# A change to a kernel

A Trainium2 kernel in raw Bass. Each change is traced through the code before it is run; then its result is given, and at the end why.

## The inputs

From the reference program:

~~~python
D_MODEL = 1024
BATCH = 1
SEQ = 256
DEPTH = 1
HEAD_DIM = 64
MOBA_HEADS = 8
SB_HEADS = 8
MOBA_WIDTH = MOBA_HEADS * HEAD_DIM
SB_WIDTH = SB_HEADS * HEAD_DIM
MOBA_BLOCK = 256
MOBA_TOPK = 3
MOBA_Q_CHUNK = 16
SB_Q_BLOCK = 128
MEM_TOKENS = 256
X_HEADS = 4
X_HEAD_DIM = 128
X_WIDTH = X_HEADS * X_HEAD_DIM
D_FF = 4 * D_MODEL
IN_COLS = 3 * MOBA_WIDTH + 3 * SB_WIDTH + 2 * D_MODEL
RMS_EPS = 1e-6
NEG = -1e30
kernel_name = "hybrid_moba_stickbreak_gated_block"
_drawn_inputs = setup_inputs
def setup_inputs(seed: int = 0) -> dict:
    key = jax.random.key(seed)
    ks = jax.random.split(key, 20)
    def w(k, shape, fan_in):
        return jax.random.normal(k, shape, jnp.float32) * (fan_in ** -0.5)
    def gain(k, shape):
        return 1.0 + 0.02 * jax.random.normal(k, shape, jnp.float32)
    L = DEPTH
    return {
        "x": jax.random.normal(ks[0], (BATCH, SEQ, D_MODEL), jnp.float32),
        "mem": jax.random.normal(ks[1], (BATCH, MEM_TOKENS, D_MODEL), jnp.float32),
        "g_mix": gain(ks[2], (L, D_MODEL)),
        "w_in": w(ks[3], (L, D_MODEL, IN_COLS), D_MODEL),
        "w_br_moba": w(ks[4], (L, MOBA_WIDTH, D_MODEL), MOBA_WIDTH),
        "w_br_sb": w(ks[5], (L, SB_WIDTH, D_MODEL), SB_WIDTH),
        "w_out": w(ks[6], (L, D_MODEL, D_MODEL), D_MODEL),
        "g_cross": gain(ks[7], (L, D_MODEL)),
        "g_mem": gain(ks[8], (L, D_MODEL)),
        "w_xq": w(ks[9], (L, D_MODEL, X_WIDTH), D_MODEL),
        "w_xkv": w(ks[10], (L, D_MODEL, 2 * X_WIDTH), D_MODEL),
        "w_xo": w(ks[11], (L, X_WIDTH, D_MODEL), X_WIDTH),
        "g_mlp": gain(ks[12], (L, D_MODEL)),
        "w_up": w(ks[13], (L, D_MODEL, D_FF), D_MODEL),
        "w_down": w(ks[14], (L, D_FF, D_MODEL), D_FF),
        "g_final": gain(ks[15], (D_MODEL,)),
    }
def setup_inputs(seed=0):
    import zlib
    import numpy as np
    out = dict(_drawn_inputs(seed))
    spreads = {}
    factors = {'g_mix': 5.273, 'g_cross': 8.0, 'g_mem': 8.0, 'g_mlp': 9.989, 'g_final': 8.056}
    for name, (base, spread) in spreads.items():
        noise = np.random.default_rng([zlib.crc32(name.encode()), seed]).standard_normal(out[name].shape)
        drawn = base * np.exp(spread * noise) if base else spread * noise
        out[name] = __import__('jax').numpy.asarray(drawn.astype(out[name].dtype))
    for name, factor in factors.items():
        out[name] = (out[name] * factor).astype(out[name].dtype)
    return out
~~~

## The kernel

This version passes the check below. Parts that the changes do not touch are left out, as marked.

~~~python
import concourse.bass as bass
from concourse import mybir
from contextlib import ExitStack
P = 128
def hybrid_layer(nc, x, mem, g_mix, w_in, w_br_moba, w_br_sb, w_out, g_cross, g_mem,
                 w_xq, w_xkv, w_xo, g_mlp, w_up, w_down, g_final, out):
    fp32, f32r = mybir.dt.float32, mybir.dt.float32r
    ACT, ALU = mybir.ActivationFunctionType, mybir.AluOpType
    AX = mybir.AxisListType.X
    SEQ, D = x.shape[1], x.shape[2]
    TOK = SEQ // P
    KT = D // P
    HEADS, DH = 8, 64
    WIDTH = HEADS * DH
    XH, XDH = 4, 128
    XW = XH * XDH
    FF = w_up.shape[2]
    RING, RAW = 4, 2
    CH = 2048
    PAIRS = FF // (2 * P)
    EPS, NEG = 1e-6, -1e30
# ... lines 22 to 25 left out
    stream = []
# ... lines 27 to 30 left out
    GATE0 = len(stream)
# ... lines 32 to 47 left out
    UP0 = len(stream)
    stream += [by_cols(w_up, 0, 8, 0, 256), by_cols(w_up, 0, 8, 256, 256), by_cols(w_down, 0, 2, 0, 1024)]
    LOOP0 = len(stream)
    ITERS = (PAIRS - 2) // 2
    LAST = LOOP0 + 4 * ITERS
# ... lines 53 to 58 left out
    with ctx:
# ... lines 60 to 69 left out
        def sb(name, shape, dt=fp32, over=None):
            return place(name, shape, dt, over)[0]
        def sem(name):
            return ctx.enter_context(nc.semaphore(name))
        raw = sb("raw", [P, RAW, CH])
        w_hi = sb("w_hi", [P, RING, CH], f32r)
        w_lo = sb("w_lo", [P, RING, CH], f32r)
        res = sb("res", [P, TOK, D])
        hT_hi = sb("hT_hi", [P, KT, SEQ], f32r)
        hT_lo = sb("hT_lo", [P, KT, SEQ], f32r)
        mT_hi = sb("mT_hi", [P, KT, SEQ], f32r)
        mT_lo = sb("mT_lo", [P, KT, SEQ], f32r)
        qkT, o = place("qkT", [P, 16, SEQ])
# ... lines 83 to 85 left out
        v_tok, o = place("v_tok", [P, TOK, 2 * WIDTH])
        mkT = sb("mkT", [P, XH, SEQ], over=o)
        mv_tok = sb("mv_tok", [P, TOK, XW], over=o + 4096)
        gfin = sb("gfin", [P, D], over=o)
        gateT, o = place("gateT", [P, 16, SEQ])
        xs = sb("xs", [P, TOK, D], over=o)
        mem_tok = sb("mem_tok", [P, TOK, D], over=o + 8192)
# ... lines 93 to 95 left out
        mo_u = sb("mo_u", [P, 2, 384])
        mo_pT = sb("mo_pT", [P, 2, 384])
        sb_aT = sb("sb_aT", [P, 2, 384])
        sb_t = sb("sb_t", [P, 384])
        sb_sp = sb("sb_sp", [P, 2, 384])
# ... lines 101 to 103 left out
        x_pT = sb("x_pT", [P, XH, 512], over=o + 8192)
        relu = sb("relu", [P, 2, 512], over=o)
        relu2 = sb("relu2", [P, 2, 512], over=o + 4096)
        ident = sb("ident", [P, P])
        neg_tri = sb("neg_tri", [P, P])
# ... lines 109 to 116 stand in the diff
        rstd = sb("rstd", [P, 5, 2])
        mo_max = sb("mo_max", [P, 2])
# ... lines 119 to 124 stand in the diff
        x_sum = sb("x_sum", [P, XH, 2])
        x_rsum = sb("x_rsum", [P, XH, 2])
        assert at[0] <= nc.sbuf_usable_end
        X, MEM, X1, X2, X3 = range(5)
        G_MIX, G_CROSS, G_MEM, G_MLP = range(0, 32, 8)
# ... lines 130 to 136 stand in the diff
        pool_step, dve_step = sem("pool_step"), sem("dve_step")
        w_hi_ready, w_lo_ready, w_used = sem("w_hi_ready"), sem("w_lo_ready"), sem("w_used")
        half_ready, sumsq_act, sumsq_dve = sem("half_ready"), sem("sumsq_act"), sem("sumsq_dve")
        rstd_ready = sem("rstd_ready")
        xs_act, xs_dve, mem_scaled = sem("xs_act"), sem("xs_dve"), sem("mem_scaled")
        gT_done, gT_ready = sem("gT_done"), sem("gT_ready")
        NAMES = {X: "x", MEM: "mem", X1: "x1", X2: "x2"}
        transposed = {n: sem(f"{s}_transposed") for n, s in NAMES.items()}
        hi_done = {n: sem(f"{s}_hi_done") for n, s in NAMES.items()}
        lo_done = {n: sem(f"{s}_lo_done") for n, s in NAMES.items()}
        qk_evac, v_evac, gate_evac = sem("qk_evac"), sem("v_evac"), sem("gate_evac")
        mo_s, mo_biased, mo_exp, mo_normed = sem("mo_s"), sem("mo_biased"), sem("mo_exp"), sem("mo_normed")
        mo_t, mo_pt, mo_av = sem("mo_t"), sem("mo_pt"), sem("mo_av")
        sb_z, sb_abs, sb_e, sb_ln = sem("sb_z"), sem("sb_abs"), sem("sb_e"), sem("sb_ln")
        sb_raw, sb_c = sem("sb_raw"), sem("sb_c")
        sb_exp, sb_av = sem("sb_exp"), sem("sb_av")
        att_hi, att_lo = sem("att_hi"), sem("att_lo")
        sig_ready = sem("sig_ready")
        mixed, mix_hi, mix_lo = sem("mixed"), sem("mix_hi"), sem("mix_lo")
        x1_ready, x2_ready = sem("x1_ready"), sem("x2_ready")
        mk_evac, mv_evac, xq_evac = sem("mk_evac"), sem("mv_evac"), sem("xq_evac")
        x_s, x_biased, x_exp, x_normed = sem("x_s"), sem("x_biased"), sem("x_exp"), sem("x_normed")
        x_t, x_pt, x_av, xo_hi, xo_lo = sem("x_t"), sem("x_pt"), sem("x_av"), sem("xo_hi"), sem("xo_lo")
        u_relu, u_sq, u_hi, u_lo = sem("u_relu"), sem("u_sq"), sem("u_hi"), sem("u_lo")
        tile_done, x3_ready, fin = sem("tile_done"), sem("x3_ready"), sem("fin")
        block = ctx.enter_context(nc.Block())
        @block.sync
        def _(sp):
            def load(c, src, slot, used=None):
                if used is not None:
                    sp.wait_ge(w_lo_ready, used)
                sp.dma_start(raw[:, slot, :].rearrange("p (k n) -> p k n", k=src.shape[1]), src)\
# ... lines 169 to 176 stand in the diff
            with sp.Fori(0, ITERS) as i:
                for j in range(4):
                    src = (up_cols if j % 2 == 0 else down_rows)(2 * i + (2 + j // 2 if j % 2 == 0 else 1 + j // 2))
                    load(None, src, (LOOP0 + j) % RAW, 4 * i + (LOOP0 + j - RAW + 1))
            load(LAST, by_cols(w_down, 2 * (PAIRS - 1), 2, 0, 1024), LAST % RAW, LAST - RAW + 1)
            sp.wait_ge(x_av, XH)
            sp.dma_start(gfin[:, :], g_final.rearrange("(a d) -> a d", a=1).to_broadcast([P, D])).then_inc(gfin_in, 16)
            for t in range(TOK):
                sp.wait_ge(fin, t + 1)
                sp.dma_start(out[0, t * P:(t + 1) * P, :], xs[:, t, :]).then_inc(stored, 16)
            sp.wait_ge(stored, 16 * TOK)
        @block.gpsimd
        def _(pool):
            steps = [0]
            def step(ins):
                steps[0] += 1
                ins.then_inc(pool_step, 1)
                pool.wait_ge(pool_step, steps[0])
            nc.gpsimd.memset(half[:, :], -0.5).then_inc(half_ready, 1)
            step(nc.gpsimd.memset(ident[:, :], 0.0))
            nc.gpsimd.affine_select(out=ident[:, :], in_=ident[:, :], compare_op=ALU.not_equal, fill=1.0, base=0,
                                    pattern=[[-1, P]], channel_multiplier=1).then_inc(ident_ready, 1)
            def rsqrt(n, t0=0, t1=TOK):
                step(nc.gpsimd.tensor_scalar(var[:, n, t0:t1], stat[:, n, t0:t1], 1.0 / D, EPS, ALU.mult, ALU.add))
                nc.gpsimd.tensor_tensor(rstd[:, n, t0:t1], var[:, n, t0:t1], half[:, t0:t1], ALU.pow)\
                    .then_inc(rstd_ready, 1)
            pool.wait_ge(half_ready, 1)
            pool.wait_ge(sumsq_act, 1)
            pool.wait_ge(sumsq_dve, 1)
            rsqrt(X)
            step(nc.gpsimd.memset(neg_ones[:, :], -1.0))
            nc.gpsimd.affine_select(out=neg_tri[:, :], in_=neg_ones[:, :], compare_op=ALU.is_ge, fill=0.0, base=0,
                                    pattern=[[-1, P]], channel_multiplier=1).then_inc(masks_ready, 1)
# ... lines 210 to 213 left out
            nc.gpsimd.tensor_copy(ident_r[:, :], ident[:, :]).then_inc(masks_ready, 1)
            step(nc.gpsimd.iota(alibi[:, 0, :], pattern=[[1, SEQ]], base=-P, channel_multiplier=-1,
                                allow_small_or_imprecise_dtypes=True))
            for h in range(HEADS - 1, -1, -1):
                step(nc.gpsimd.tensor_scalar(alibi[:, h, :], alibi[:, 0, :], 2.0 ** (-8.0 * (h + 1) / HEADS), 0.0,
                                             ALU.mult, ALU.add))
            for h in range(HEADS):
                last = nc.gpsimd.affine_select(out=alibi[:, h, :], in_=alibi[:, h, :], compare_op=ALU.is_ge, fill=NEG,
                                               base=P, pattern=[[-1, SEQ]], channel_multiplier=1)
                last.then_inc(alibi_ready, 1)
            pool.wait_ge(sumsq_dve, 2)
# ... lines 225 to 234 stand in the diff
            return bank[banks[k // per]][:, SEQ * (k % per):SEQ * (k % per) + SEQ]
        def bank_full(n, k):
            per = T_BANKS[n][1]
            return (k // per + 1) * per
        def flat(t):
            return t.rearrange("p b t -> p (b t)")
        @block.scalar
# ... lines 242 to 248 stand in the diff
                if used is not None:
                    act.wait_ge(w_used, used)
                copy(w_hi[:, slot, :], raw[:, rslot, :], ACT.Copy).then_inc(w_hi_ready, 1)
            def split(c):
                split_hi(c % RING, c % RAW, 16 * (c // RAW + 1), c - RING + 1 if c >= RING else None)
            def high_T(n, k, dst, g):
                act.wait_ge(transposed[n], bank_full(n, k))
# ... lines 256 to 276 stand in the diff
                    split(12)
# ... lines 278 to 299 stand in the diff
                copy(sb_t[:, :], sb_t[:, :], ACT.Ln, bias=1.0).then_inc(sb_ln, 1)
                act.wait_ge(mo_biased, h + 1)
                for q, (a, b) in enumerate(((0, 128), (128, 384))):
# ... lines 303 to 320 stand in the diff
            for n in range(2):
                for b in range(2):
                    s = gateT[:, 8 * b + 4 * n:8 * b + 4 * n + 4, :]
                    copy(s, s, ACT.Sigmoid).then_inc(sig_ready, 1)
                if n == 0:
                    split(24)
            for j in range(4):
                act.wait_ge(mixed, j + 1)
                copy(flat(mixT_hi[:, 2 * j:2 * j + 2, :]), gated_a[:, j % 2, :], ACT.Copy).then_inc(mix_hi, 1)
# ... lines 330 to 334 left out
            act.wait_ge(w_used, MK[1] + 1)
            copy(flat(mkT[:, 2:4, :]), bank[4][:, :], ACT.Copy).then_inc(mk_evac, 1)
# ... lines 337 to 345 left out
            for h in range(XH):
                act.wait_ge(x_biased, h + 1)
                for t in range(TOK):
                    last = copy(x_p[:, h, SEQ * t:SEQ * t + SEQ], bank[h][:, SEQ * t:SEQ * t + SEQ], ACT.Exp,
                                bias=x_bias[:, h, t:t + 1], scale=x_scale[:, t:t + 1],
                                accum_out=x_sum[:, h, t:t + 1])
# ... lines 352 to 358 left out
            for p in range(2):
                act.wait_ge(x_av, 2 * p + 2)
                copy(flat(aT_hi[:, 2 * p:2 * p + 2, :]), bank[p][:, :], ACT.Copy).then_inc(xo_hi, 1)
# ... lines 362 to 366 left out
            def square_relu(b, used, relu_free, mine):
                act.wait_ge(w_used, used)
                if relu_free is not None:
                    act.wait_ge(u_sq, relu_free)
                copy(relu[:, b, :], bank[b][:, :], ACT.Relu).then_inc(u_relu, 1)
                act.wait_ge(u_relu, mine)
                copy(flat(aT_hi[:, 4 + 2 * b:6 + 2 * b, :]), relu[:, b, :], ACT.Square).then_inc(u_hi, 1)
            square_relu(0, UP0 + 1, None, 1)
            square_relu(1, UP0 + 2, None, 2)
            with act.Fori(0, ITERS) as i:
                for j in range(2):
                    for s in (2 * j + 1, 2 * j + 2):
# ... lines 379 to 386 stand in the diff
            def step(ins):
                steps[0] += 1
                ins.then_inc(dve_step, 1)
                dve.wait_ge(dve_step, steps[0])
            sub = ALU.subtract
            def low(dst, whole, high):
                return nc.vector.tensor_tensor(dst, whole, high.bitcast(fp32), sub)
            def split_lo(slot, rslot, hi):
                dve.wait_ge(w_hi_ready, hi)
                low(w_lo[:, slot, :], raw[:, rslot, :], w_hi[:, slot, :]).then_inc(w_lo_ready, 1)
            def split(c):
                split_lo(c % RING, c % RAW, c + 1)
            def low_T(n, k, hi, lo, g):
                dve.wait_ge(hi_done[n], bank_full(n, k))
                nc.vector.scalar_tensor_tensor(lo[:, k, :], t_tile(n, k), gT[:, g + k:g + k + 1],
                                               hi[:, k, :].bitcast(fp32), ALU.mult, sub).then_inc(lo_done[n], 1)
# ... lines 403 to 427 stand in the diff
                    .then_inc(mem_scaled, 1)
            for k in range(KT):
                low_T(MEM, k, mT_hi, mT_lo, G_MEM)
                if k == 3:
# ... lines 432 to 443 stand in the diff
                for q, (a, b, c) in enumerate(((0, 128, 128), (128, 384, 0))):
                    last = nc.vector.tensor_tensor_reduce(out=mo_u[:, h % 2, a:b], in0=bank[MO_S][:, a:b],
                                                          in1=alibi[:, h, c:SEQ], scale=1.0, scalar=-3e38,
# ... lines 447 to 472 stand in the diff
                dve.wait_ge(w_used, BR0 + 2 * n + 1)
                dve.wait_ge(sig_ready, 2 * n + 1)
                if j >= 2:
                    dve.wait_ge(mix_hi, j - 1)
                nc.vector.tensor_tensor(gated_a[:, jj, :], bank[4 * n + jj][:, :], flat(gateT[:, 2 * j:2 * j + 2, :]),
                                        ALU.mult)
                dve.wait_ge(w_used, BR0 + 2 * n + 2)
# ... lines 480 to 484 left out
                dve.wait_ge(mix_hi, j + 1)
                low(flat(mixT_lo[:, 2 * j:2 * j + 2, :]), gated_a[:, jj, :], flat(mixT_hi[:, 2 * j:2 * j + 2, :]))\
                    .then_inc(mix_lo, 1)
                if j == 1:
                    split(25)
# ... lines 490 to 501 stand in the diff
            add_residual(0, OUT0 + 4, (0, 1, 2, 3), x1_ready)
            dve.wait_ge(x1_ready, TOK)
            for t in range(TOK):
                last = sum_squares(xs[:, t, :], res[:, t, :], X1, t)
            last.then_inc(sumsq_dve, 1)
            split(32)
# ... lines 508 to 510 left out
            dve.wait_ge(rstd_ready, 3)
            step(nc.vector.tensor_scalar(x_scale[:, :], rstd[:, X1, :], XDH ** -0.5, None, ALU.mult))
            for h in range(XH):
# ... lines 514 to 516 left out
                nc.vector.scalar_tensor_tensor(x_bias[:, h, :], x_max[:, h, :], -1.0, x_scale[:, :], ALU.mult,
                                               ALU.mult).then_inc(x_biased, 1)
            split(34)
            for h in range(XH):
                dve.wait_ge(x_exp, h + 1)
                step(nc.vector.reciprocal(x_rsum[:, h, :], x_sum[:, h, :]))
                for t in range(TOK):
                    s = x_p[:, h, SEQ * t:SEQ * t + SEQ]
                    last = nc.vector.tensor_scalar(s, s, x_rsum[:, h, t:t + 1], None, ALU.mult)
# ... lines 526 to 541 left out
            for t in range(TOK):
                last = sum_squares(xs[:, t, :], res[:, t, :], X2, t)
# ... lines 544 to 546 left out
            def square_low(b, n):
                dve.wait_ge(u_relu, n)
                nc.vector.tensor_tensor(relu2[:, b, :], relu[:, b, :], relu[:, b, :], ALU.mult).then_inc(u_sq, 1)
# ... lines 550 to 553 left out
            square_low(0, 1)
            square_low(1, 2)
            with dve.Fori(0, ITERS) as i:
                for j in range(2):
                    for s in (2 * j + 1, 2 * j + 2):
# ... lines 559 to 584 stand in the diff
                for k, m in order:
                    if kt_wait and m == 0:
                        kt_wait(k)
                    at_ = k * cols + m * P
                    wh, wl = w_hi[:, slot, at_:at_ + P], w_lo[:, slot, at_:at_ + P]
                    first = k == 0 and (m == 0 or not kt_wait)
                    for n, (w, v) in enumerate(((wh, xh), (wh, xl), (wl, xh))):
                        last = mm(outs[m], w, v[:, k0 + k, :], start=first and n == 0, stop=k == nk - 1 and n == 2,
                                  skip_group_check=bool(kt_wait))
                last.then_inc(w_used, 1)
            def weights_move(slot, xh, xl, k0, nk, outs, used, start, stop, tiles=False):
# ... lines 596 to 609 stand in the diff
            def transpose_stream(n, src, before=None):
                for k in range(KT):
                    if before:
                        before(k)
                    for t in range(TOK):
# ... lines 615 to 631 stand in the diff
                    c = 8 + 2 * b + j
                    weights_move(c % RING, hT_hi, hT_lo, 4 * j, 4, [[bank[2 * b]], [bank[2 * b + 1]]], c + 1,
# ... lines 634 to 650 stand in the diff
                z = bank[SB_Z[h % 2]]
                if h >= 2:
                    pe.wait_ge(sb_exp, h - 1)
                mm(z[:, 0:256], k[:, 0:P], q, start=True, stop=False, skip_group_check=True)
                mm(z[:, 256:384], k[:, P:SEQ], q[:, P:SEQ], start=False, stop=False, skip_group_check=True)
                if h == 0:
# ... lines 657 to 675 stand in the diff
                        mm(z[:, 256:384], neg_tri[:, :], sp_[:, 256:384], start=False, stop=True,
                           skip_group_check=True).then_inc(sb_c, 1)
                        pe.wait_ge(mo_normed, h + 1)
# ... lines 679 to 687 stand in the diff
                for b, (o, a_, done) in enumerate(((bank[MO_O], mo_pT, mo_av), (bank[SB_O], sb_aT, sb_av))):
                    if b == 1:
                        pe.wait_ge(sb_exp, h + 1)
                    v0 = b * WIDTH + DH * h
                    a_ = a_[:, h % 2, :]
                    mm(o[r, 0:256], v_tok[:, 0, v0:v0 + DH], a_[:, 0:256], start=True, stop=False)
                    mm(o[r, 128:256], v_tok[:, 1, v0:v0 + DH], a_[:, 256:384], start=False, stop=True)\
                        .then_inc(done, 1)
            pe.wait_ge(gate_evac, 8)
# ... lines 697 to 699 left out
            for n in range(2):
                for b in range(2):
                    c = BR0 + 2 * n + b
                    o = 4 * n + 2 * b
                    if c == BR0 + 1:
                        pe.wait_ge(mo_pt, HEADS)
                    if c == BR0 + 2:
                        pe.wait_ge(sb_exp, HEADS)
# ... lines 708 to 725 left out
            for h in range(XH):
                pe.wait_ge(xq_evac, h // 2 + 1)
                for t in range(TOK):
                    last = mm(bank[h][:, SEQ * t:SEQ * t + SEQ], xqT[:, h, t * P:(t + 1) * P], mkT[:, h, :],
# ... lines 730 to 732 left out
            for h in range(XH):
# ... lines 734 to 737 left out
                for kt in range(2):
                    for t in range(TOK):
                        last = tr(b_[:, SEQ * kt + P * t:SEQ * kt + P * t + P],
                                  x_p[:, h, SEQ * t + P * kt:SEQ * t + P * kt + P], ident[:, :])
                last.then_inc(x_t, 1)
            pe.wait_ge(mv_evac, TOK)
            for h in range(XH):
                pe.wait_ge(x_pt, h + 1)
                for kt in range(2):
                    last = mm(bank[h // 2][:, SEQ * (h % 2):SEQ * (h % 2) + SEQ], mv_tok[:, kt, XDH * h:XDH * h + XDH],
                              x_pT[:, h, SEQ * kt:SEQ * kt + SEQ], start=kt == 0, stop=kt == 1)
                last.then_inc(x_av, 1)
# ... lines 750 to 753 left out
            pe.wait_ge(x2_ready, TOK)
            transpose_stream(X2, res)
            def up(b, slot, used, relus, kt_wait=None):
                if relus is not None:
                    pe.wait_ge(u_relu, relus)
                weights_T(slot, hT_hi, hT_lo, 0, KT, halves(b), used, kt_wait)
# ... lines 760 to 767 stand in the diff
                for j in range(2):
                    c = LOOP0 + 2 * j
                    up(j, c % RING, 4 * i + (c + 1), 2 * i + (j + 1))
                    down(1 - j, (c + 1) % RING, 4 * i + (c + 2), 2 * i + (j + 2))
            down((PAIRS - 1) % 2, LAST % RING, LAST + 1, PAIRS, stop=True)
_INS = ['x', 'mem', 'g_mix', 'w_in', 'w_br_moba', 'w_br_sb', 'w_out', 'g_cross', 'g_mem', 'w_xq', 'w_xkv', 'w_xo',
# ... lines 774 to 788 left out
~~~

## The check

Each version is built for the chip and then run in the instruction-level simulator with its race detector on. The run must end, and the outputs must be finite and agree with the reference within bounds. A version can fail by a data race, a semaphore race, a deadlock, NaN or inf, wrong values, a read of memory that it has not written, or a refusal by the build. The simulator fills memory that was never written with NaN and refuses most reads of bytes that still belong to an earlier tile.

## Change 1, to the kernel above

~~~diff
--- before.py
+++ after.py
@@ -109,8 +109,11 @@
         neg_ones = sb("neg_ones", [P, P])
         ident_r = sb("ident_r", [P, P], f32r)
         future_r = sb("future_r", [P, 2, P], f32r)
-        g_rows = sb("g_rows", [32, P])
+        g_mix_rows = sb("g_mix_rows", [8, P])
+        g_rows = sb("g_rows", [24, P])
         gT = sb("gT", [P, 32])
+        rstd_diag = sb("rstd_diag", [P, SEQ])
+        rstd_row = sb("rstd_row", [P, 2, SEQ])
         half = sb("half", [P, 2])
         stat = sb("stat", [P, 5, 2])
         var = sb("var", [P, 5, 2])
@@ -119,6 +122,7 @@
         mo_nmax = sb("mo_nmax", [P, 2])
         mo_sum = sb("mo_sum", [P, 2])
         mo_rsum = sb("mo_rsum", [P, 2])
+        x3_ms = sb("x3_ms", [P, TOK, 2])
         x_scale = sb("x_scale", [P, 2])
         x_max = sb("x_max", [P, XH, 2])
         x_bias = sb("x_bias", [P, XH, 2])
@@ -130,7 +134,10 @@
         bank = [ctx.enter_context(nc.psum_tensor(f"bank{i}", [P, 512], fp32))[:, :] for i in range(8)]
         MO_S, MO_PT, SB_Z, MO_O, SB_O = 2, 3, (4, 5), 6, 7
         x_in = [sem(f"x_in{t}") for t in range(TOK)]
-        g_in, mem_in, gfin_in = sem("g_in"), sem("mem_in"), sem("gfin_in")
+        g_mix_in, g_in, first_in, first_hi, first_lo = (sem(n) for n in ("g_mix_in", "g_in", "first_in", "first_hi",
+                                                                         "first_lo"))
+        diag_ready, row_done, row_ready = sem("diag_ready"), sem("row_done"), sem("row_ready")
+        mem_in, gfin_in = sem("mem_in"), sem("gfin_in")
         raw_in = [sem(f"raw_in{s}") for s in range(RAW)]
         stored = sem("stored")
         ident_ready, masks_ready, alibi_ready = sem("ident_ready"), sem("masks_ready"), sem("alibi_ready")
@@ -169,8 +176,10 @@
                     .then_inc(raw_in[slot], 16)
             for t in range(TOK):
                 sp.dma_start(res[:, t, :], x[0, t * P:(t + 1) * P, :]).then_inc(x_in[t], 16)
-            for c in range(RAW):
-                load(c, stream[c], c)
+            first = raw[:, 0, :].rearrange("p (k n) -> p k n", k=KT)
+            sp.dma_start(first[:, 0:4, :], stream[0][:, 0:4, :]).then_inc(first_in, 16)
+            sp.dma_start(first[:, 4:8, :], stream[0][:, 4:8, :]).then_inc(raw_in[0], 16)
+            load(1, stream[1], 1)
             sp.dma_start(mem_tok[:, :, :], mem[0, :, :].rearrange("(t p) d -> p t d", p=P)).then_inc(mem_in, 16)
             for c in range(RAW, LOOP0):
                 load(c, stream[c], c % RAW, c - RAW + 1)
@@ -225,10 +234,12 @@
             rsqrt(MEM)
             pool.wait_ge(sumsq_dve, 3)
             rsqrt(X1)
-            pool.wait_ge(sumsq_act, 2)
-            rsqrt(X3, 0, 1)
-            pool.wait_ge(sumsq_dve, 4)
-            rsqrt(X3, 1, 2)
+            for t in range(TOK):
+                pool.wait_ge(sumsq_act, 2 * t + 3)
+                step(nc.gpsimd.tensor_scalar(var[:, X3, t:t + 1], x3_ms[:, t, 0:1], x3_ms[:, t, 1:2], EPS, ALU.add,
+                                             ALU.add))
+                nc.gpsimd.tensor_tensor(rstd[:, X3, t:t + 1], var[:, X3, t:t + 1], half[:, 0:1], ALU.pow)\
+                    .then_inc(rstd_ready, 1)
         T_BANKS = {X: (range(8), 1), MEM: ((4, 5, 6, 7), 2), X1: ((0, 1, 2, 3), 2), X2: ((0, 1, 7, 4), 2)}
         def t_tile(n, k):
             banks, per = T_BANKS[n]
@@ -242,7 +253,8 @@
         def _(act):
             copy = nc.scalar.activation
             nc.scalar.preload_act_table_set("natural_log_exp_and_others")
-            for j, g in enumerate((g_mix, g_cross, g_mem, g_mlp)):
+            act.dma_start(g_mix_rows[:, :], g_mix[0, :].rearrange("(k p) -> k p", p=P)).then_inc(g_mix_in, 16)
+            for j, g in enumerate((g_cross, g_mem, g_mlp)):
                 act.dma_start(g_rows[8 * j:8 * j + 8, :], g[0, :].rearrange("(k p) -> k p", p=P)).then_inc(g_in, 16)
             def split_hi(slot, rslot, arrived, used=None):
                 act.wait_ge(raw_in[rslot], arrived)
@@ -256,21 +268,20 @@
                 copy(dst[:, k, :], t_tile(n, k), ACT.Copy, scale=gT[:, g + k:g + k + 1]).then_inc(hi_done[n], 1)
             act.wait_ge(x_in[0], 16)
             copy(xs[:, 0, :], res[:, 0, :], ACT.Square, accum_out=stat[:, X, 0:1]).then_inc(sumsq_act, 1)
-            act.wait_ge(rstd_ready, 1)
-            copy(xs[:, 0, :], res[:, 0, :], ACT.Copy, scale=rstd[:, X, 0:1]).then_inc(xs_act, 1)
             act.wait_ge(gT_ready, 1)
             for k in range(KT):
                 high_T(X, k, hT_hi, G_MIX)
-                if k == 3:
-                    split(0)
+                if k == 2:
+                    act.wait_ge(first_in, 16)
+                    copy(w_hi[:, 0, 0:CH // 2], raw[:, 0, 0:CH // 2], ACT.Copy).then_inc(first_hi, 1)
+            act.wait_ge(raw_in[0], 16)
+            copy(w_hi[:, 0, CH // 2:CH], raw[:, 0, CH // 2:CH], ACT.Copy).then_inc(w_hi_ready, 1)
             for c in range(1, RING):
                 split(c)
             with act.Fori(0, 2) as i:
                 for j in range(4):
-                    act.wait_ge(w_used, 4 * i + (j + 1))
-                    copy(flat(qkT[:, bass.ds(8 * i + 2 * j, 2), :]), bank[j][:, :], ACT.Copy,
-                         scale=DH ** -0.5 if j < 2 else 1.0).then_inc(qk_evac, 1)
-                    split_hi(j, j % 2, 32 * i + 16 * (j // 2 + 3))
+                    split_hi(j, j % 2, 32 * i + 16 * (j // 2 + 3), 4 * i + (j + 1))
+            act.wait_ge(gT_ready, 2)
             for k in range(KT):
                 high_T(MEM, k, mT_hi, G_MEM)
                 if k == 3:
@@ -278,22 +289,19 @@
             for b in range(2):
                 act.wait_ge(w_used, 10 + 2 * b)
                 for t in range(TOK):
-                    copy(v_tok[:, t, b * WIDTH:(b + 1) * WIDTH], bank[2 * b + t][:, :], ACT.Copy).then_inc(v_evac, 1)
+                    copy(v_tok[:, t, b * WIDTH:(b + 1) * WIDTH], bank[2 * b + t][:, :], ACT.Copy,
+                         scale=rstd[:, X, t:t + 1]).then_inc(v_evac, 1)
                 split(13 + b)
-            def evac_gate(g):
-                act.wait_ge(w_used, GATE0 + g + 1)
-                copy(flat(gateT[:, 2 * g:2 * g + 2, :]), bank[g % 2][:, :], ACT.Copy).then_inc(gate_evac, 1)
             def att_high(p):
                 act.wait_ge(mo_av, 2 * p + 2)
                 copy(aT_hi[:, p, :], bank[MO_O][:, 0:SEQ], ACT.Copy).then_inc(att_hi, 1)
                 act.wait_ge(sb_av, 2 * p + 2)
                 copy(aT_hi[:, 4 + p, :], bank[SB_O][:, 0:SEQ], ACT.Copy).then_inc(att_hi, 1)
-            for h in range(HEADS):
-                z = bank[SB_Z[h % 2]][:, 0:384]
+            def softplus_exp(h):
                 act.wait_ge(sb_z, h + 1)
                 if h:
                     act.wait_ge(sb_raw, h)
-                copy(sb_t[:, :], z, ACT.Abs).then_inc(sb_abs, 1)
+                copy(sb_t[:, :], bank[SB_Z[h % 2]][:, 0:384], ACT.Abs).then_inc(sb_abs, 1)
                 act.wait_ge(sb_abs, h + 1)
                 copy(sb_t[:, :], sb_t[:, :], ACT.Exp, scale=-1.0).then_inc(sb_e, 1)
                 act.wait_ge(sb_e, h + 1)
@@ -303,18 +311,18 @@
                     last = copy(mo_u[:, h % 2, a:b], mo_u[:, h % 2, a:b], ACT.Exp, bias=mo_nmax[:, q:q + 1],
                                 accum_out=mo_sum[:, q:q + 1])
                 last.then_inc(mo_exp, 1)
-                if h:
-                    evac_gate(h - 1)
-                split(GATE0 + h + 3)
-                if h >= 2 and h % 2 == 0:
-                    att_high(h // 2 - 1)
+            split(15)
+            softplus_exp(0)
+            for h in range(HEADS):
                 act.wait_ge(sb_c, h + 1)
                 if h >= 2:
                     act.wait_ge(sb_av, h - 1)
-                copy(sb_aT[:, h % 2, :], z, ACT.Exp).then_inc(sb_exp, 1)
-            evac_gate(7)
-            att_high(3)
-            split(23)
+                copy(sb_aT[:, h % 2, :], bank[SB_Z[h % 2]][:, 0:384], ACT.Exp).then_inc(sb_exp, 1)
+                if h + 1 < HEADS:
+                    softplus_exp(h + 1)
+                split(GATE0 + h + 4)
+                if h % 2:
+                    att_high(h // 2)
             act.wait_ge(w_used, MK[0] + 1)
             copy(flat(mkT[:, 0:2, :]), bank[0][:, :], ACT.Copy).then_inc(mk_evac, 1)
             act.wait_ge(gate_evac, 8)
@@ -379,8 +387,11 @@
                         c = LOOP0 + s
                         split_hi(c % RING, c % RAW, 32 * i + 16 * (c // RAW + 1), 4 * i + (c - RING + 1))
                     square_relu(j, 4 * i + (LOOP0 + 2 * j + 1), 2 * i + (j + 1), 2 * i + (j + 3))
-            act.wait_ge(x3_ready, 1)
-            copy(xs[:, 0, :], res[:, 0, :], ACT.Square, accum_out=stat[:, X3, 0:1]).then_inc(sumsq_act, 1)
+            for t in range(TOK):
+                for c in range(2):
+                    act.wait_ge(x3_ready, 2 * t + c + 1)
+                    copy(relu[:, c, :], res[:, t, 512 * c:512 * c + 512], ACT.Square, scale=D ** -0.5,
+                         accum_out=x3_ms[:, t, c:c + 1]).then_inc(sumsq_act, 1)
         @block.vector
         def _(dve):
             steps = [0]
@@ -403,25 +414,44 @@
             def sum_squares(scratch, src, n, t):
                 return nc.vector.tensor_tensor_reduce(out=scratch, in0=src, in1=src, scale=1.0, scalar=0.0,
                                                       op0=ALU.mult, op1=ALU.add, accum_out=stat[:, n, t:t + 1])
+            dve.wait_ge(gT_done, 1)
+            nc.vector.tensor_copy(gT[:, 0:8], bank[7][:, 256:264]).then_inc(gT_ready, 1)
             dve.wait_ge(x_in[1], 16)
             sum_squares(xs[:, 1, :], res[:, 1, :], X, 1).then_inc(sumsq_dve, 1)
-            dve.wait_ge(gT_done, 1)
-            nc.vector.tensor_copy(gT[:, :], bank[7][:, 256:288]).then_inc(gT_ready, 1)
-            dve.wait_ge(rstd_ready, 1)
-            nc.vector.tensor_scalar(xs[:, 1, :], res[:, 1, :], rstd[:, X, 1:2], None, ALU.mult).then_inc(xs_dve, 1)
             for k in range(KT):
                 low_T(X, k, hT_hi, hT_lo, G_MIX)
-                if k == 3:
-                    split(0)
+                if k == 2:
+                    dve.wait_ge(first_hi, 1)
+                    low(w_lo[:, 0, 0:CH // 2], raw[:, 0, 0:CH // 2], w_hi[:, 0, 0:CH // 2]).then_inc(first_lo, 1)
+            dve.wait_ge(w_hi_ready, 1)
+            low(w_lo[:, 0, CH // 2:CH], raw[:, 0, CH // 2:CH], w_hi[:, 0, CH // 2:CH]).then_inc(w_lo_ready, 1)
+            dve.wait_ge(rstd_ready, 1)
+            dve.wait_ge(ident_ready, 1)
+            for t in range(TOK):
+                last = nc.vector.tensor_scalar(rstd_diag[:, t * P:(t + 1) * P], ident[:, :], rstd[:, X, t:t + 1], -1.0,
+                                               ALU.mult, ALU.mult)
+            last.then_inc(diag_ready, 1)
             for c in range(1, RING):
                 split(c)
+                if c == 1:
+                    dve.wait_ge(row_done, 1)
+                    for j in range(2):
+                        last = nc.vector.tensor_copy(rstd_row[:, j, :], bank[6][:, 0:SEQ])
+                    last.then_inc(row_ready, 1)
             dve.wait_ge(mem_in, 16)
             for t in range(TOK):
                 last = sum_squares(xs[:, t, :], mem_tok[:, t, :], MEM, t)
             last.then_inc(sumsq_dve, 1)
+            dve.wait_ge(row_ready, 1)
             with dve.Fori(0, 2) as i:
                 for j in range(4):
+                    dve.wait_ge(w_used, 4 * i + (j + 1))
+                    nc.vector.scalar_tensor_tensor(flat(qkT[:, bass.ds(8 * i + 2 * j, 2), :]), bank[j][:, :],
+                                                   DH ** -0.5 if j < 2 else 1.0, flat(rstd_row[:, :, :]),
+                                                   ALU.mult, ALU.mult).then_inc(qk_evac, 1)
                     split_lo(j, j % 2, 4 * i + (j + 5))
+            dve.wait_ge(gT_done, 2)
+            nc.vector.tensor_copy(gT[:, 8:32], bank[4][:, 0:24]).then_inc(gT_ready, 1)
             dve.wait_ge(rstd_ready, 2)
             for t in range(TOK):
                 nc.vector.tensor_scalar(mem_tok[:, t, :], mem_tok[:, t, :], rstd[:, MEM, t:t + 1], None, ALU.mult)\
@@ -432,12 +462,12 @@
                     split(12)
             split(13)
             split(14)
+            split(15)
             def att_low(p):
                 for b, o in enumerate((MO_O, SB_O)):
                     dve.wait_ge(att_hi, 2 * p + b + 1)
                     low(aT_lo[:, 4 * b + p, :], bank[o][:, 0:SEQ], aT_hi[:, 4 * b + p, :]).then_inc(att_lo, 1)
-            dve.wait_ge(alibi_ready, HEADS)
-            for h in range(HEADS):
+            def scores(h):
                 dve.wait_ge(mo_s, h + 1)
                 if h >= 2:
                     dve.wait_ge(mo_t, h - 1)
@@ -447,26 +477,32 @@
                                                           op0=ALU.add, op1=ALU.max, accum_out=mo_max[:, q:q + 1])
                 step(last)
                 nc.vector.tensor_scalar(mo_nmax[:, :], mo_max[:, :], -1.0, None, ALU.mult).then_inc(mo_biased, 1)
+                dve.wait_ge(sb_ln, h + 1)
+                if h >= 2:
+                    dve.wait_ge(sb_c, h - 1)
+                nc.vector.scalar_tensor_tensor(sb_sp[:, h % 2, :], bank[SB_Z[h % 2]][:, 0:384], 0.0, sb_t[:, :],
+                                               ALU.max, ALU.add).then_inc(sb_raw, 1)
                 dve.wait_ge(mo_exp, h + 1)
                 step(nc.vector.reciprocal(mo_rsum[:, :], mo_sum[:, :]))
                 for q, (a, b) in enumerate(((0, 128), (128, 384))):
                     last = nc.vector.tensor_scalar(mo_u[:, h % 2, a:b], mo_u[:, h % 2, a:b], mo_rsum[:, q:q + 1], None,
                                                    ALU.mult)
                 last.then_inc(mo_normed, 1)
-                dve.wait_ge(sb_ln, h + 1)
-                if h >= 2:
-                    dve.wait_ge(sb_c, h - 1)
-                nc.vector.scalar_tensor_tensor(sb_sp[:, h % 2, :], bank[SB_Z[h % 2]][:, 0:384], 0.0, sb_t[:, :],
-                                               ALU.max, ALU.add).then_inc(sb_raw, 1)
+            dve.wait_ge(alibi_ready, HEADS)
+            scores(0)
+            for h in range(HEADS):
                 dve.wait_ge(mo_t, h + 1)
                 if h >= 2:
                     dve.wait_ge(mo_av, h - 1)
                 nc.vector.tensor_copy(mo_pT[:, h % 2, :], bank[MO_PT][:, 0:384]).then_inc(mo_pt, 1)
-                split(GATE0 + h + 3)
-                if h >= 2 and h % 2 == 0:
-                    att_low(h // 2 - 1)
-            att_low(3)
-            split(23)
+                if h + 1 < HEADS:
+                    scores(h + 1)
+                dve.wait_ge(w_used, GATE0 + h + 1)
+                nc.vector.tensor_tensor(flat(gateT[:, 2 * h:2 * h + 2, :]), bank[h % 2][:, :],
+                                        flat(rstd_row[:, :, :]), ALU.mult).then_inc(gate_evac, 1)
+                split(GATE0 + h + 4)
+                if h % 2:
+                    att_low(h // 2)
             split(24)
             for j in range(4):
                 n, jj = j // 2, j % 2
@@ -490,12 +526,13 @@
                     split(26)
             for c in range(27, 32):
                 split(c)
-            def wait_tile(t, n, used):
-                dve.wait_ge(*((tile_done, n + 1) if t == 0 else (w_used, used)))
+            def wait_tile(t, c, n, used):
+                i = 2 * t + c
+                dve.wait_ge(*((tile_done, 3 * n + i + 1) if i < 3 else (w_used, used)))
             def add_residual(n, used, banks, done):
                 for t in range(TOK):
-                    wait_tile(t, n, used)
                     for c in range(2):
+                        wait_tile(t, c, n, used)
                         s = res[:, t, 512 * c:512 * c + 512]
                         last = nc.vector.tensor_tensor(s, bank[banks[2 * t + c]][:, :], s, ALU.add)
                     last.then_inc(done, 1)
@@ -559,26 +596,34 @@
                         c = LOOP0 + s
                         split_lo(c % RING, c % RAW, 4 * i + (c + 1))
                     square_low(j, 2 * i + (j + 3))
-            for t in range(TOK):
-                wait_tile(t, 2, LAST + 1)
-                for c in range(2):
-                    s = res[:, t, 512 * c:512 * c + 512]
-                    last = nc.vector.scalar_tensor_tensor(s, bank[(2, 3, 5, 6)[2 * t + c]][:, :],
-                                                          rstd[:, X2, t:t + 1], s, ALU.mult, ALU.add)
-                last.then_inc(x3_ready, 1)
-            dve.wait_ge(x3_ready, TOK)
-            sum_squares(xs[:, 1, :], res[:, 1, :], X3, 1).then_inc(sumsq_dve, 1)
+            def x3(t, c):
+                wait_tile(t, c, 2, LAST + 1)
+                s = res[:, t, 512 * c:512 * c + 512]
+                nc.vector.scalar_tensor_tensor(s, bank[(2, 3, 5, 6)[2 * t + c]][:, :], rstd[:, X2, t:t + 1], s,
+                                               ALU.mult, ALU.add).then_inc(x3_ready, 1)
+            def gain(t):
+                dve.wait_ge(x3_ready, TOK * (t + 1))
+                step(nc.vector.tensor_tensor(xs[:, t, :], res[:, t, :], gfin[:, :], ALU.mult))
+            def normed(t):
+                dve.wait_ge(rstd_ready, 4 + t)
+                nc.vector.tensor_scalar(xs[:, t, :], xs[:, t, :], rstd[:, X3, t:t + 1], None, ALU.mult)\
+                    .then_inc(fin, 1)
+            x3(0, 0)
+            x3(0, 1)
             dve.wait_ge(gfin_in, 16)
-            for t in range(TOK):
-                dve.wait_ge(rstd_ready, 4 + t)
-                nc.vector.scalar_tensor_tensor(xs[:, t, :], res[:, t, :], rstd[:, X3, t:t + 1], gfin[:, :], ALU.mult,
-                                               ALU.mult).then_inc(fin, 1)
+            gain(0)
+            x3(1, 0)
+            x3(1, 1)
+            normed(0)
+            gain(1)
+            normed(1)
         @block.tensor
         def _(pe):
             mm, tr = nc.tensor.matmul, nc.tensor.transpose
             def weights_T(slot, xh, xl, k0, nk, outs, used, kt_wait=None):
                 cols = CH // nk
-                pe.wait_ge(w_lo_ready, used)
+                if used is not None:
+                    pe.wait_ge(w_lo_ready, used)
                 order = [(k, m) for m in range(len(outs)) for k in range(nk)]
                 if kt_wait:
                     order = [(k, m) for k in range(nk) for m in range(len(outs))]
@@ -596,14 +641,15 @@
                 cols = CH // nk
                 pe.wait_ge(w_lo_ready, used)
                 for t in range(TOK):
-                    for k in range(nk):
-                        sh, sl = xh[:, k0 + k, t * P:(t + 1) * P], xl[:, k0 + k, t * P:(t + 1) * P]
-                        for n, (s, w) in enumerate(((sh, w_hi), (sh, w_lo), (sl, w_hi))):
-                            for c in range(cols // 512):
-                                last = mm(outs[t][c], s, w[:, slot, k * cols + 512 * c:k * cols + 512 * c + 512],
-                                          start=start and k == 0 and n == 0, stop=stop and k == nk - 1 and n == 2)
-                    if tiles and t == 0:
-                        last.then_inc(tile_done, 1)
+                    for cs in ([[0], [1]] if tiles else [range(cols // 512)]):
+                        for k in range(nk):
+                            sh, sl = xh[:, k0 + k, t * P:(t + 1) * P], xl[:, k0 + k, t * P:(t + 1) * P]
+                            for n, (s, w) in enumerate(((sh, w_hi), (sh, w_lo), (sl, w_hi))):
+                                for c in cs:
+                                    last = mm(outs[t][c], s, w[:, slot, k * cols + 512 * c:k * cols + 512 * c + 512],
+                                              start=start and k == 0 and n == 0, stop=stop and k == nk - 1 and n == 2)
+                        if tiles and (t, cs) != (TOK - 1, [1]):
+                            last.then_inc(tile_done, 1)
                 last.then_inc(w_used, 1)
             def halves(b):
                 return [bank[b][:, 0:SEQ], bank[b][:, SEQ:2 * SEQ]]
@@ -615,17 +661,33 @@
                         last = tr(t_tile(n, k)[:, t * P:(t + 1) * P], src[:, t, k * P:(k + 1) * P], ident[:, :])
                     last.then_inc(transposed[n], 1)
             pe.wait_ge(ident_ready, 1)
-            pe.wait_ge(g_in, 64)
-            tr(bank[7][:, 256:288], g_rows[:, :], ident[0:32, 0:32]).then_inc(gT_done, 1)
-            pe.wait_ge(xs_act, 1)
-            pe.wait_ge(xs_dve, 1)
-            transpose_stream(X, xs, lambda k: pe.wait_ge(gT_ready, 1) if k == KT - 1 else None)
+            pe.wait_ge(g_mix_in, 16)
+            tr(bank[7][:, 256:264], g_mix_rows[:, :], ident[0:8, 0:8]).then_inc(gT_done, 1)
+            for t in range(TOK):
+                pe.wait_ge(x_in[t], 16)
+                for k in range(KT):
+                    if k == KT - 1 and t == 0:
+                        pe.wait_ge(gT_ready, 1)
+                    last = tr(t_tile(X, k)[:, t * P:(t + 1) * P], res[:, t, k * P:(k + 1) * P], ident[:, :])
+                    if t == TOK - 1:
+                        last.then_inc(transposed[X], 1)
+            def first_tiles(k):
+                pe.wait_ge(lo_done[X], k + 1)
+                if k == KT // 2:
+                    pe.wait_ge(w_lo_ready, 1)
             for j in range(4):
-                weights_T(j, hT_hi, hT_lo, 0, KT, halves(j), j + 1,
-                          (lambda k: pe.wait_ge(lo_done[X], k + 1)) if j == 0 else None)
+                pe.wait_ge(*((first_lo, 1) if j == 0 else (w_lo_ready, j + 1)))
+                weights_T(j, hT_hi, hT_lo, 0, KT, halves(j), None, first_tiles if j == 0 else None)
+                if j == 0:
+                    pe.wait_ge(diag_ready, 1)
+                    pe.wait_ge(masks_ready, 1)
+                    mm(bank[6][:, 0:SEQ], neg_ones[:, :], rstd_diag[:, :], start=True, stop=True).then_inc(row_done, 1)
             for j in range(4):
                 pe.wait_ge(qk_evac, j + 1)
                 weights_T(j, hT_hi, hT_lo, 0, KT, halves(j), 4 + j + 1)
+            pe.wait_ge(g_in, 48)
+            pe.wait_ge(lo_done[X], KT)
+            tr(bank[4][:, 0:24], g_rows[:, :], ident[0:24, 0:24]).then_inc(gT_done, 1)
             for b in range(2):
                 pe.wait_ge(qk_evac, 4 + 2 * b + 2)
                 for j in range(2):
@@ -634,17 +696,13 @@
                                  j == 0, j == 1)
                     if c == 8:
                         pe.wait_ge(mem_scaled, TOK)
-                        transpose_stream(MEM, mem_tok, lambda k: pe.wait_ge(lo_done[X], KT) if k == 0 else None)
-            pe.wait_ge(lo_done[MEM], KT)
-            for h in range(HEADS):
-                c = GATE0 + h
+                        transpose_stream(MEM, mem_tok, lambda k: pe.wait_ge(gT_ready, 2) if k == 0 else None)
+            def scores(h):
                 r = slice(DH * (h % 2), DH * (h % 2) + DH)
                 q, k = qkT[r, h // 2, :], qkT[r, 4 + h // 2, :]
                 s = bank[MO_S]
                 if h:
                     pe.wait_ge(mo_biased, h)
-                else:
-                    pe.wait_ge(v_evac, 4)
                 mm(s[:, 0:128], q[:, 0:P], k[:, 0:P], start=True, stop=True)
                 mm(s[:, 128:384], q[:, P:SEQ], k, start=True, stop=True).then_inc(mo_s, 1)
                 q, k = qkT[r, 8 + h // 2, :], qkT[r, 12 + h // 2, :]
@@ -657,19 +715,24 @@
                     pe.wait_ge(masks_ready, 2)
                 mm(z[:, 0:384].rearrange("p (b q) -> p b q", b=3)[:, 0:3:2, :], ident_r[:, :], future_r[:, :, :],
                    start=False, stop=False, skip_group_check=True).then_inc(sb_z, 1)
+            pe.wait_ge(lo_done[MEM], KT)
+            pe.wait_ge(v_evac, 4)
+            scores(0)
+            for h in range(HEADS):
+                c = GATE0 + h
                 if h >= 2:
                     pe.wait_ge(gate_evac, h - 1)
-                g = halves(h % 2)
                 pe.wait_ge(w_lo_ready, c + 1)
                 for m in range(2):
                     for kk in range(KT):
                         a = kk * 256 + m * P
                         wh, wl = w_hi[:, c % RING, a:a + P], w_lo[:, c % RING, a:a + P]
                         for n, (w, v) in enumerate(((wh, hT_hi), (wh, hT_lo), (wl, hT_hi))):
-                            last = mm(g[m], w, v[:, kk, :], start=kk == 0 and n == 0, stop=kk == KT - 1 and n == 2)
+                            last = mm(halves(h % 2)[m], w, v[:, kk, :], start=kk == 0 and n == 0,
+                                      stop=kk == KT - 1 and n == 2)
                     if m == 0:
+                        z, sp_ = bank[SB_Z[h % 2]], sb_sp[:, h % 2, :]
                         pe.wait_ge(sb_raw, h + 1)
-                        sp_ = sb_sp[:, h % 2, :]
                         mm(z[:, 0:256], neg_tri[:, :], sp_[:, 0:256], start=False, stop=False, skip_group_check=True)
                         mm(z[:, 128:256], neg_ones[:, :], sp_[:, 256:384], start=False, stop=False,
                            skip_group_check=True)
@@ -679,9 +742,12 @@
                         if h:
                             pe.wait_ge(mo_pt, h)
                         for j in range(3):
-                            last = tr(bank[MO_PT][:, P * j:P * j + P], mo_u[:, h % 2, P * j:P * j + P], ident[:, :])
-                        last.then_inc(mo_t, 1)
+                            t = tr(bank[MO_PT][:, P * j:P * j + P], mo_u[:, h % 2, P * j:P * j + P], ident[:, :])
+                        t.then_inc(mo_t, 1)
+                        if h + 1 < HEADS:
+                            scores(h + 1)
                 last.then_inc(w_used, 1)
+                r = slice(DH * (h % 2), DH * (h % 2) + DH)
                 pe.wait_ge(mo_pt, h + 1)
                 if h >= 2 and h % 2 == 0:
                     pe.wait_ge(att_lo, h)
@@ -760,8 +826,7 @@
             def down(b, slot, used, lows, start=False, stop=False):
                 pe.wait_ge(u_lo, lows)
                 weights_move(slot, aT_hi, aT_lo, 4 + 2 * b, 2, acc, used, start, stop, tiles=stop)
-            pe.wait_ge(lo_done[X2], KT)
-            up(0, UP0 % RING, UP0 + 1, None)
+            up(0, UP0 % RING, UP0 + 1, None, lambda k: pe.wait_ge(lo_done[X2], k + 1))
             up(1, (UP0 + 1) % RING, UP0 + 2, None)
             down(0, (UP0 + 2) % RING, UP0 + 3, 1, start=True)
             with pe.Fori(0, ITERS) as i:
~~~

### Trace

1. The hunks, in order.
- Buffers: `g_mix_rows` [8,P], `g_rows` [24,P], `rstd_diag`, `rstd_row`, `x3_ms`; new semaphores `first_*`, `diag_ready`, `row_done`, `row_ready`, `g_mix_in`.
- SP: chunk 0 arrives in two halves (`first_in`, `raw_in[0]`).
- Pool: X3 statistics come from `x3_ms`, on `sumsq_act`.
- ACT: x is no longer scaled; `w_hi` 0 in halves; qk and gate evacuations leave; v is scaled by `rstd`; head loop rotated; X3 squares into `relu`.
- DVE: `gT` in two parts, `rstd_row`, qk and gate evacuations, rotated heads, `wait_tile` per bank, new x3/gain/normed tail.
- PE: raw x transposes, rstd row in bank 6, gains in bank 4, rotated heads, `tiles` by column half, `up(0, ...)` with a per-k wait.

2. Chunk 0. Columns 0:1024 wait `first_in` 16, columns 1024:2048 wait `raw_in[0]` 16. Chunk 2 in slot 0 still expects 32. DVE reads the first half after `first_hi`. PE begins after `first_lo`, and `first_tiles(4)` waits `w_lo_ready` 1; with 256 columns per k, k=4 starts at column 1024 exactly. The halves line up.

3. x transposes and `gT`. PE writes all eight banks for t=0, then t=1, counting `transposed[X]` in the second pass. Could k=7 touch bank 7 while DVE reads columns 256:264? `pe.wait_ge(gT_ready, 1)` at k=7, t=0 orders it. ACT's scratch square into `xs[:,0]` precedes its `hi_done[X]`, on which DVE waits before its MEM scratch write there.

4. rstd row. The diagonal holds -rstd and `neg_ones` holds -1, so the product gives +rstd on each row. `masks_ready` 1 follows the stepped memset of `neg_ones`; `ident_ready` covers the identity. Bank 6 held x tile k=6; PE has passed `lo_done[X]` 8 in chunk 0. DVE does split(1), needing nothing from the row, then waits `row_done`; PE emits the row before chunk 1. No cycle, and both operands are written.

5. qk loop. i=0, j=0: `w_used` 1, bank 0 evacuated, `split_lo` waits `w_hi_ready` 5; ACT supplies chunk 4 after `raw_in[0]` 48 and `w_used` 1. i=1, j=3: `w_used` 8, `w_hi_ready` 12. PE waits `qk_evac` j+1 before reusing bank j. The scalar_tensor_tensor takes one PSUM tensor, which is legal for VectorE. v is scaled per token; ACT reads `rstd` after `gT_ready` 2, which DVE posts after its `rstd_ready` 1 wait.

6. Gains. `g_rows` holds cross, mem, mlp, landing in `gT` 8:32, matching G_CROSS=8. Bank 4 is free by `lo_done[X]` 8; MEM transposes into it wait `gT_ready` 2. DVE finishes its loop with `w_used` 8, which PE gives before the gain transpose.

7. Head loop. Is there a cycle? h=0: PE scores(0); ACT Abs/Exp/Ln; DVE `mo_biased` 1, `sb_raw` 1, `mo_normed` 1; PE gate half, `sb_c` 1, `mo_t` 1, scores(1) on `mo_biased` 1. h=2: PE scores(3) needs `sb_exp` 2, given in ACT trip 1; PE needs `att_lo` 2, posted at the end of DVE trip 1, after ACT `att_high(0)` on `mo_av` 2, from PE trip 1. h=7: split(23) needs `w_used` 20, then `att_high(3)`. Splits run 15, then 16 to 23, on both engines. WAR on `mo_nmax` is held by `mo_exp`; on `sb_t` by `sb_raw`. The order is consistent.

8. Gate evacuation by DVE writes gateT over xs and mem_tok after `w_used` 13+, behind the MEM transposes. ACT's sigmoids sit behind `act.wait_ge(gate_evac, 8)`. This closes.

9. `tiles`. Group n gives three `tile_done`; DVE waits 3n+1, 3n+2, 3n+3, then `w_used`. The banks of the two column halves differ, so reads and writes do not share a bank.

10. X3. `sumsq_act` goes 1, then 2 to 5; Pool waits 3 and 5. The ACT scale D**-0.5 makes the two sums a mean square, and Pool adds them and EPS. The `relu` scratch follows DVE's last read of it via `x3_ready`. The second use of each `relu` half is a same-engine rewrite; the Trainium skill states that ScalarE's queue is strict FIFO. gain is stepped before normed reads `xs`.

11. `up(0, UP0 % RING, UP0 + 1, None, lambda k: pe.wait_ge(lo_done[X2], k + 1))` replaces a wait for `lo_done[X2]` 8. Here `T_BANKS` gives X2 `((0, 1, 7, 4), 2)`: bank 0 holds k=0 in columns 0:256 and k=1 in 256:512. `up(0)` writes `halves(0)`, both parts of bank 0. In step 3 each X tile had its own bank; this one does not.

12. Does another line protect k=1? `low_T` for k=0 waits `hi_done` 2, so ACT has read both tiles. DVE then posts `lo_done[X2]` 1 after tile 0 only, and its next instruction reads bank 0 columns 256:512. PE, on value 1, runs k=0, m=0 with start into bank 0 columns 0:256, then m=1 into 256:512. The wait for 2 comes only with k=1, after those writes. So PE writes bank 0, including the bytes of tile 1, against DVE's read. The Trainium skill's PSUM page says TensorE writing and VectorE reading one bank and quadrant at once is a collision, even at different columns.

13. The remaining candidate is `w_lo_ready` UP0+1, waited on inside `weights_T`. It would help only if DVE split chunk UP0 after `low_T` of k=1. Those DVE lines are left out. The ring frees that slot when chunk UP0-4 is used, well before X2, so an early split is possible, but it cannot be read. Bank 1, with tiles 2 and 3, is not touched until `up(1)`, after `lo_done[X2]` 8; banks 7 and 4 are not touched by `up(0)`.

14. Forecast: the one access without a printed ordering is PE's write to bank 0 after `lo_done[X2]` 1 against DVE's read of tile 1. The detector should report it as a data race or bank conflict, unless the unseen split order happens to cover it. Everything else traced closes.

Verdict before the run: it fails with a data race (chance of passing: 14 in 100).

### Result

The version failed with a data race.

~~~text
PsumBankConflict: PSUM bank conflict (core 0): PE WRITE(bank0) and the earlier DVE READ(bank0) both use PSUM bank 0, partitions 0-31, and nothing orders them: the earlier instruction is DVE instruction #239 and engine PE is only synchronized with DVE instructions through #238.
Prior Instruction I-1256 : DVE TensorScalarPtr wait:S[x2_hi_done]>=2 out=[dt.float32r@hT_lo_54_set+256:[[2048, 128], [1, 256]]] in=[dt.float32@bank0_set+256:[[512, 128], [1, 256]], dt.float32@gT_89_set+25:[[32, 128], [1, 1]], dt.float32@hT_hi_53_set+256:[[2048, 128], [1, 256]]] op0=AluOpType.mult reverse0=False op1=AluOpType.subtract reverse1=False apply_transpose=False is_tensor_scalar_addr=False is_scalar_tensor_tensor=True is_tensor_tensor_scan=False negate_second_output=False  update:S[x2_lo_done]++1
Current Instruction I-3169 :  PE Matmult wait:S[x2_lo_done]>=1 out=[dt.float32@bank0_set:[[512, 128], [1, 256]]] in=[dt.float32r@hT_hi_53_set:[[2048, 128], [1, 256]], dt.float32r@w_hi_50_set:[[8192, 128], [1, 128]]] start_tensor_calc=True stop_tensor_calc=False tile_size=(128, 128) tile_position=(0, 0) 
~~~

## Trying a fix

Steps 11 and 12 found this fault. The earlier DVE instruction #239 is `low_T` for k=1, reading `bank0_set+256`; the current PE matmul into bank 0 waits only for `x2_lo_done` 1, so instruction #238 is the last it knows. The first wait must ask for 2, since bank 0 holds two X2 tiles.

~~~diff
--- before.py
+++ after.py
@@ -827,5 +827,5 @@
                 pe.wait_ge(u_lo, lows)
                 weights_move(slot, aT_hi, aT_lo, 4 + 2 * b, 2, acc, used, start, stop, tiles=stop)
-            up(0, UP0 % RING, UP0 + 1, None, lambda k: pe.wait_ge(lo_done[X2], k + 1))
+            up(0, UP0 % RING, UP0 + 1, None, lambda k: pe.wait_ge(lo_done[X2], max(k + 1, 2)))
             up(1, (UP0 + 1) % RING, UP0 + 2, None)
             down(0, (UP0 + 2) % RING, UP0 + 3, 1, start=True)
~~~

At k=0 PE now waits for both low parts of bank 0, and DVE posts them after ACT's reads of that bank. Later k keep their own counts, and `up(1, ...)` starts after 8, so no cycle appears. The X stream has one tile per bank and needs no such change. The remaining risk lies in the tail, unreached so far: `relu` is rewritten by ACT with no wait on its own first write, and `tile_done` counts three per group. Chance of passing: 77 in 100.

The patched version failed with a data race.

~~~text
RaceCondition: Single-core race (core 0)
WRITE(relu_80) without proper synchronization with prior op WRITE(relu_80) which is Activation instruction #223, but this WRITE is only synchronized with Activation instructions through #222.
Prior Instruction I-764 : ACT Activation wait:S[x3_ready]>=1 out=[dt.float32@relu_80_set:[[1024, 128], [1, 512]], dt.float32@x3_ms_100_set:[[4, 128], [1, 1]]] in=[dt.float32@res_52_set:[[2048, 128], [1, 512]], 0, 0.03125, 0] func=ActivationFunctionType.Square  update:S[sumsq_act]++1
Current Instruction I-768 : ACT Activation wait:S[x3_ready]>=3 out=[dt.float32@relu_80_set:[[1024, 128], [1, 512]], dt.float32@x3_ms_100_set+2:[[4, 128], [1, 1]]] in=[dt.float32@res_52_set+1024:[[2048, 128], [1, 512]], 0, 0.03125, 0] func=ActivationFunctionType.Square  update:S[sumsq_act]++1
~~~

### A second try, on top of the first

The first fault is gone: the bank 0 conflict is no longer reported, and the run has reached the tail, where a second fault it hid shows. There the change lets ACT square the four half tiles into `relu[:, c, :]`. Instruction #223 is the square for t=0, c=0, waiting for `x3_ready` 1 and writing `relu` at 0. The square for t=1, c=0, waiting for 3, writes the same 512 columns. DVE's x3 updates never wait for ACT, so `x3_ready` 3 proves nothing about #223, and ACT is ordered only through #222. Step 10 took queue order as enough; it is not completion. The c=1 pair has the same gap. The start leaves `sumsq_act` at 1 and the two t=0 squares bring it to 3, so a wait for 2 * t + 1 before each pair covers both halves.

~~~diff
--- before.py
+++ after.py
@@ -389,4 +389,5 @@
                     square_relu(j, 4 * i + (LOOP0 + 2 * j + 1), 2 * i + (j + 1), 2 * i + (j + 3))
             for t in range(TOK):
+                act.wait_ge(sumsq_act, 2 * t + 1)
                 for c in range(2):
                     act.wait_ge(x3_ready, 2 * t + c + 1)
~~~

For t=0 the wait for 1 is met by ACT's early square of x; for t=1 the wait for 3 needs both completed t=0 squares. Neither depends on a later instruction, so no cycle arises, and Pool's counts 3 and 5 stay right. What follows is short: Pool's two steps, `gain`, `normed` and the stores, whose reads each have a wait. A remaining risk is wrong values, which no run has yet compared. Chance of passing: 87 in 100.

The patched version passed the check.

The patched version passes, so both reported faults are gone; it was not run on a chip. Both patches cure by a wait. The second asks for one count more than t=1, c=0 needs, which is `sumsq_act` 2; t=1, c=1 needs the 3. Nothing in the printed code reads the squares in `relu` after they are written, only their sums in `x3_ms`, so this pair could not change an output; the wait gives the order that the check asks for. Two wordings need correcting. "unreached so far" is false for `tile_done`: X1 and X2 had used two of its three groups. "never wait for ACT" holds for the tail squares only, since `down` waits for `u_lo`. No run tested a hunk alone.

## Why change 1 failed

The rule for bank 0 is on the Trainium skill's PSUM page: TensorE writing and VectorE reading one bank and quadrant at once collide, whatever the columns. Before the change, PE's wait for `lo_done[X2]` KT covered all reads of the X2 tiles. By that page a chip would be harmed where the two overlap: an error and wrong reads. Not run on a chip.

The rule for `relu` is that queue order on ScalarE is not completion: a second write there needs a wait that shows the first has completed, directly or through another engine that waited for it, or an explicit drain. The old tail squared one tile into `xs[:, 0, :]` on ACT, so no second square into that buffer followed on ACT.

The trace in hindsight. The forecast of a race at bank 0 was right, and steps 11 and 12 decided it.

Step 10 is false where it takes ScalarE's strict FIFO queue as enough for the second use of each `relu` half. The first run stopped before that point; the second reported the pair for c=0. So step 14's "Everything else traced closes" is false as well.

Step 13 left open whether the wait for `w_lo_ready` UP0+1 covered the read of tile 1, because the DVE lines are left out. The first run settles it: that wait did not cover the read.

To carry over. When a wait for all tiles is relaxed to a wait per tile, check how many tiles share each PSUM bank that the waiting matmul overwrites; the first wait must cover every read of that bank. When one engine other than TensorE reuses a scratch buffer, look between the two writes for a wait that counts the first, directly or through another engine that waited for it, or for an explicit drain.
